# Dilated attention branch reworked to process heads in pairs, with new PSUM placement for scores and outputs

A Trainium2 kernel in Tile, reviewed for correctness before it was run.

## The reference

~~~python
import jax, jax.numpy as jnp
from jax import lax
import numpy as np
D_MODEL = 1024
BATCH = 1
SEQ = 256
DEPTH = 2
HEAD_DIM = 64
A_GROUPS = 4
A_CHUNK = 128
A_GROUP_DIM = 128
A_WIDTH = A_GROUPS * A_GROUP_DIM
B_PATTERNS = ((128, 1), (512, 4), (2048, 16))
B_GROUPS = len(B_PATTERNS)
B_HEADS_PER_GROUP = 4
B_WIDTH = B_GROUPS * B_HEADS_PER_GROUP * HEAD_DIM
B_OUT = B_HEADS_PER_GROUP * HEAD_DIM
B_QBLOCK = 128
C_HEADS = 8
C_WIDTH = C_HEADS * HEAD_DIM
C_QBLOCK = 128
N_BRANCH = 3
SPLIT_A = 2 * A_WIDTH
SPLIT_B = SPLIT_A + 3 * B_WIDTH
SPLIT_C = SPLIT_B + 3 * C_WIDTH
IN_COLS = SPLIT_C + N_BRANCH * D_MODEL
D_FF = 2816
EPS = 1e-6
kernel_name = "hybrid_gated_gmlp_dilated_stickbreaking_block"
def rms_norm(x, g):
    xf = x.astype(jnp.float32)
    y = xf * lax.rsqrt(jnp.mean(xf * xf, axis=-1, keepdims=True) + EPS)
    return (y * g.astype(jnp.float32)).astype(x.dtype)
def layer_norm(x, g, b):
    xf = x.astype(jnp.float32)
    mu = jnp.mean(xf, axis=-1, keepdims=True)
    xc = xf - mu
    y = xc * lax.rsqrt(jnp.mean(xc * xc, axis=-1, keepdims=True) + EPS)
    return (y * g.astype(jnp.float32) + b.astype(jnp.float32)).astype(x.dtype)
def swiglu(h, wi, wo):
    gate, up = jnp.split(h @ wi, 2, axis=-1)
    return (jax.nn.silu(gate) * up) @ wo
def chunked_spatial_gating(z, ln_g, ln_b, w_s, b_s):
    u, v = jnp.split(z, 2, axis=-1)
    v = layer_norm(v, ln_g, ln_b)
    bsz, s = v.shape[0], v.shape[1]
    n_chunks = s // A_CHUNK
    v = v.reshape(bsz, n_chunks, A_CHUNK, A_GROUPS, A_GROUP_DIM)
    causal = jnp.tril(jnp.ones((A_CHUNK, A_CHUNK), dtype=bool))
    w = jnp.where(causal, w_s, 0)
    sv = jnp.einsum('gts,bcsgd->bctgd', w, v) + b_s.T[:, :, None]
    return u * sv.reshape(bsz, s, A_WIDTH)
def dilated_attention(q, k, v):
    bsz, s = q.shape[0], q.shape[1]
    n_blocks = s // B_QBLOCK
    scale = HEAD_DIM ** -0.5
    q_blocks = q.reshape(bsz, n_blocks, B_QBLOCK, B_GROUPS, B_HEADS_PER_GROUP, HEAD_DIM).swapaxes(0, 1)
    starts = jnp.arange(n_blocks) * B_QBLOCK
    def block(args):
        q_blk, start = args
        t = start + jnp.arange(B_QBLOCK)
        outs, maxes, sums = [], [], []
        for g, (window, dil) in enumerate(B_PATTERNS):
            n_keys = window // dil + 1
            idx = t[:, None] - dil * jnp.arange(n_keys)[None, :]
            valid = idx >= 0
            idx = jnp.maximum(idx, 0)
            kg = k[:, :, g][:, idx]
            vg = v[:, :, g][:, idx]
            sc = jnp.einsum('bthd,btjhd->bhtj', q_blk[:, :, g], kg).astype(jnp.float32) * scale
            sc = jnp.where(valid[None, None], sc, -jnp.inf)
            m = jnp.max(sc, axis=-1, keepdims=True)
            p = jnp.exp(sc - m)
            l = jnp.sum(p, axis=-1, keepdims=True)
            o = jnp.einsum('bhtj,btjhd->bhtd', p, vg.astype(jnp.float32)) / l
            outs.append(o)
            maxes.append(m)
            sums.append(l)
        m_all = jnp.stack(maxes)
        wts = jnp.stack(sums) * jnp.exp(m_all - jnp.max(m_all, axis=0, keepdims=True))
        out = jnp.sum(wts * jnp.stack(outs), axis=0) / jnp.sum(wts, axis=0)
        return out.transpose(0, 2, 1, 3).astype(q.dtype)
    out = lax.map(block, (q_blocks, starts))
    return out.swapaxes(0, 1).reshape(bsz, s, B_OUT)
def stick_breaking_attention(q, k, v):
    bsz, s = q.shape[0], q.shape[1]
    n_blocks = s // C_QBLOCK
    scale = HEAD_DIM ** -0.5
    q_blocks = q.reshape(bsz, n_blocks, C_QBLOCK, C_HEADS, HEAD_DIM).swapaxes(0, 1)
    starts = jnp.arange(n_blocks) * C_QBLOCK
    kpos = jnp.arange(s)
    v32 = v.astype(jnp.float32)
    def block(args):
        q_blk, start = args
        t = start + jnp.arange(C_QBLOCK)
        z = jnp.einsum('bthd,bshd->bhts', q_blk, k).astype(jnp.float32) * scale
        causal = kpos[None, :] < t[:, None]
        log_one_minus = jnp.where(causal, jax.nn.log_sigmoid(-z), 0.0)
        after = lax.cumsum(log_one_minus, axis=3, reverse=True) - log_one_minus
        a = jnp.where(causal, jnp.exp(jax.nn.log_sigmoid(z) + after), 0.0)
        o = jnp.einsum('bhts,bshd->bthd', a, v32)
        return o.astype(q.dtype)
    out = lax.map(block, (q_blocks, starts))
    return out.swapaxes(0, 1).reshape(bsz, s, C_WIDTH)
def hybrid_mixer(h, w_in, a_ln_g, a_ln_b, a_ws, a_bs, w_pa, w_pb, w_pc, w_o):
    bsz, s = h.shape[0], h.shape[1]
    proj = h @ w_in
    za, qkv_b, qkv_c, gate_pre = jnp.split(proj, [SPLIT_A, SPLIT_B, SPLIT_C], axis=-1)
    y_a = chunked_spatial_gating(jax.nn.gelu(za), a_ln_g, a_ln_b, a_ws, a_bs)
    qb, kb, vb = [t.reshape(bsz, s, B_GROUPS, B_HEADS_PER_GROUP, HEAD_DIM)
                  for t in jnp.split(qkv_b, 3, axis=-1)]
    y_b = dilated_attention(qb, kb, vb)
    qc, kc, vc = [t.reshape(bsz, s, C_HEADS, HEAD_DIM) for t in jnp.split(qkv_c, 3, axis=-1)]
    y_c = stick_breaking_attention(qc, kc, vc)
    g_a, g_b, g_c = jnp.split(jax.nn.sigmoid(gate_pre), 3, axis=-1)
    merged = g_a * (y_a @ w_pa) + g_b * (y_b @ w_pb) + g_c * (y_c @ w_pc)
    return merged @ w_o
def setup_inputs(seed: int = 0) -> dict:
    key = jax.random.key(seed)
    ks = jax.random.split(key, 24)
    f32 = jnp.float32
    def dense(k, fan_in, fan_out):
        return jax.random.normal(k, (DEPTH, fan_in, fan_out), f32) * fan_in ** -0.5
    def gain(k, n):
        return 1.0 + 0.01 * jax.random.normal(k, (DEPTH, n), f32)
    return {
        "x": jax.random.normal(ks[0], (BATCH, SEQ, D_MODEL), f32),
        "ffn1_pre_g": gain(ks[1], D_MODEL),
        "ffn1_wi": dense(ks[2], D_MODEL, 2 * D_FF),
        "ffn1_wo": dense(ks[3], D_FF, D_MODEL),
        "ffn1_post_g": gain(ks[4], D_MODEL),
        "mix_pre_g": gain(ks[5], D_MODEL),
        "w_in": dense(ks[6], D_MODEL, IN_COLS),
        "a_ln_g": gain(ks[7], A_WIDTH),
        "a_ln_b": 0.01 * jax.random.normal(ks[8], (DEPTH, A_WIDTH), f32),
        "a_ws": jax.random.normal(ks[9], (DEPTH, A_GROUPS, A_CHUNK, A_CHUNK), f32) * A_CHUNK ** -0.5,
        "a_bs": 1.0 + 0.01 * jax.random.normal(ks[10], (DEPTH, A_GROUPS, A_CHUNK), f32),
        "w_pa": dense(ks[11], A_WIDTH, D_MODEL),
        "w_pb": dense(ks[12], B_OUT, D_MODEL),
        "w_pc": dense(ks[13], C_WIDTH, D_MODEL),
        "w_o": dense(ks[14], D_MODEL, D_MODEL),
        "mix_post_g": gain(ks[15], D_MODEL),
        "ffn2_pre_g": gain(ks[16], D_MODEL),
        "ffn2_wi": dense(ks[17], D_MODEL, 2 * D_FF),
        "ffn2_wo": dense(ks[18], D_FF, D_MODEL),
        "ffn2_post_g": gain(ks[19], D_MODEL),
    }
def reference(x, ffn1_pre_g, ffn1_wi, ffn1_wo, ffn1_post_g, mix_pre_g, w_in, a_ln_g, a_ln_b,
              a_ws, a_bs, w_pa, w_pb, w_pc, w_o, mix_post_g, ffn2_pre_g, ffn2_wi, ffn2_wo,
              ffn2_post_g):
    for l in range(DEPTH):
        h = rms_norm(x, ffn1_pre_g[l])
        x = x + 0.5 * rms_norm(swiglu(h, ffn1_wi[l], ffn1_wo[l]), ffn1_post_g[l])
        h = rms_norm(x, mix_pre_g[l])
        y = hybrid_mixer(h, w_in[l], a_ln_g[l], a_ln_b[l], a_ws[l], a_bs[l],
                         w_pa[l], w_pb[l], w_pc[l], w_o[l])
        x = x + rms_norm(y, mix_post_g[l])
        h = rms_norm(x, ffn2_pre_g[l])
        x = x + 0.5 * rms_norm(swiglu(h, ffn2_wi[l], ffn2_wo[l]), ffn2_post_g[l])
    return x
_first_inputs = setup_inputs
def setup_inputs(seed=0):
    import zlib
    import numpy as np
    out = dict(_first_inputs(seed))
    spreads = {}
    factors = {'ffn1_pre_g': 5.431,
     'ffn1_post_g': 8.0,
     'mix_pre_g': 4.333,
     'a_ln_g': 8.0,
     'a_ln_b': 8.0,
     'a_bs': 8.0,
     'mix_post_g': 5.567,
     'ffn2_pre_g': 8.0,
     'ffn2_post_g': 8.0}
    for name, (base, spread) in spreads.items():
        noise = np.random.default_rng([zlib.crc32(name.encode()), seed]).standard_normal(out[name].shape)
        drawn = base * np.exp(spread * noise) if base else spread * noise
        out[name] = __import__('jax').numpy.asarray(drawn.astype(out[name].dtype))
    for name, factor in factors.items():
        out[name] = (out[name] * factor).astype(out[name].dtype)
    return out
_narrow_inputs = setup_inputs
def setup_inputs(seed=0):
    out = dict(_narrow_inputs(seed))
    wider = {'a_ln_g': 8.83,
     'a_ln_b': 9.02,
     'a_bs': 6.19,
     'mix_post_g': 4.34,
     'ffn2_pre_g': 5.66,
     'ffn2_post_g': 8.03}
    for name, times in wider.items():
        mean = out[name].mean()
        out[name] = (mean + times * (out[name] - mean)).astype(out[name].dtype)
    return out
_drawn_inputs = setup_inputs
def setup_inputs(seed=0):
    import zlib
    import numpy as np
    out = dict(_drawn_inputs(seed))
    spreads = {}
    factors = {}
    for name, (base, spread) in spreads.items():
        noise = np.random.default_rng([zlib.crc32(name.encode()), seed]).standard_normal(out[name].shape)
        drawn = base * np.exp(spread * noise) if base else spread * noise
        out[name] = __import__('jax').numpy.asarray(drawn.astype(out[name].dtype))
    for name, factor in factors.items():
        out[name] = (out[name] * factor).astype(out[name].dtype)
    return out
~~~

## The kernel before

This version passed the check below.

~~~python
import numpy as np
import heapq
import concourse.bass as bass
import concourse.tile as tile
from concourse import mybir
from concourse._compat import with_exitstack
from concourse.masks import make_identity
F32 = mybir.dt.float32
F32R = mybir.dt.float32r
BF16 = mybir.dt.bfloat16
AF = mybir.ActivationFunctionType
ALU = mybir.AluOpType
P = 128
DM = 1024
SEQ = 256
DEPTH = 2
DFF = 2816
NT = 2
KD = 8
NCH = DFF // 256
HD = 64
EPS = 1e-6
NEG = -1.0e30
UNITS = 106
NOSYNC = mybir.DependencyInfo(mybir.DependencyClass.NoSync, mybir.DependencyReason.DATA)
HOT = 60
HOT2 = 60
HF = (slice(0, 512), slice(512, 1024))
def f32(ap):
    return ap.bitcast(F32)
class Flag:
    on = False
class Clock:
    def __init__(self):
        self.now, self.ev, self.n, self.busy = 0.0, [], 0, False
    def start(self, co, delay=0.0):
        self.n += 1
        heapq.heappush(self.ev, (self.now + delay, self.n, co))
    def tick(self):
        if self.busy:
            return
        self.busy = True
        while self.ev and self.ev[0][0] <= self.now:
            co = heapq.heappop(self.ev)[2]
            try:
                self.start(co, next(co))
            except StopIteration:
                pass
        self.busy = False
    def pe(self, us):
        self.now += us
        self.tick()
    def until(self, cond):
        while not cond():
            assert self.ev
            self.now = max(self.now, self.ev[0][0])
            self.tick()
@with_exitstack
def trunk(ctx, tc, x, wpk, gains, lnp, wst, bst, consts, out, depth=DEPTH):
    nc = tc.nc
    V, S, G, T = nc.vector, nc.scalar, nc.gpsimd, nc.tensor
    ck = Clock()
    cp = ctx.enter_context(tc.tile_pool(name="cp", bufs=1))
    rp = ctx.enter_context(tc.tile_pool(name="rp", bufs=2))
    sp = ctx.enter_context(tc.tile_pool(name="sp", bufs=4))
    psc = ctx.enter_context(tc.tile_pool(name="psc", bufs=4, space=bass.MemoryType.PSUM))
    pmm = ctx.enter_context(tc.tile_pool(name="pmm", bufs=2, space=bass.MemoryType.PSUM))
    ptr = ctx.enter_context(tc.tile_pool(name="ptr", bufs=2, space=bass.MemoryType.PSUM))
    cnt = [0]
    def nm(s):
        cnt[0] += 1
        return f"{s}_{cnt[0]}"
    def sc_tile(n):
        return psc.tile([P, 512], F32, tag="sc", name=nm(n))
    def tr_tile(n):
        return ptr.tile([P, 512], F32, tag="tr", name=nm(n))
    def w3_tile(n):
        return sp.tile([P, 768], F32, tag="w3", name=nm(n), bufs=4)
    NU = UNITS * depth
    RING = 8
    raws, halves, place = {}, {}, {}
    st_ = {"dma": 0, "pos": 0, "ring": 0, "free": RING}
    lastdma = [None]
    def load(dst, src):
        i = nc.sync.dma_start(dst, src)
        if lastdma[0] is not None:
            tc.add_manual_dep(i.ins, lastdma[0].ins.name, NOSYNC, reason="load order")
        lastdma[0] = i
    def dma_to(n):
        while st_["dma"] < min(n, NU):
            u = st_["dma"]
            t = rp.tile([P, 2048], F32, tag="raw", name=f"raw{u}", bufs=2)
            for q in range(2 if u == 0 else 1):
                c = slice(1024 * q, 1024 * q + 1024) if u == 0 else slice(0, 2048)
                load(t[:, c], wpk[u][:, c])
            raws[u] = t
            st_["dma"] += 1
    def splitter():
        for u in range(NU):
            dma_to(u + 2)
            halves[u] = []
            for q in range(2):
                gate = place.get(u)
                while st_["free"] <= 0 if gate is None else not gate.on:
                    yield 0.2
                    gate = place.get(u)
                if gate is not None:
                    h = sp.tile([P, 1024], F32R, tag="q4", name=f"hi{u}_{q}", bufs=9)
                    lo = sp.tile([P, 1024], F32R, tag="q4", name=f"lo{u}_{q}", bufs=9)
                else:
                    st_["free"] -= 1
                    h = rp.tile([P, 1024], F32R, tag="hi", name=f"hi{u}_{q}", bufs=RING)
                    lo = rp.tile([P, 1024], F32R, tag="lo", name=f"lo{u}_{q}", bufs=RING)
                r = raws[u][:, 1024 * q:1024 * q + 1024]
                S.copy(h, r)
                V.tensor_sub(lo, r, f32(h))
                halves[u].append((h, lo))
                yield 1.2
    def wcols(u, c, n):
        h, lo = halves[u][c // 1024]
        c %= 1024
        return h[:, c:c + n], lo[:, c:c + n]
    def take(n):
        u0 = st_["pos"]
        st_["pos"] += n
        return list(range(u0, u0 + n))
    def have(u, q):
        ck.until(lambda: u in halves and len(halves[u]) > q)
    def release(u):
        if u not in place:
            st_["free"] += 1
    ident = cp.tile([P, P], F32, tag="ident", name="ident")
    make_identity(nc, ident)
    mh = cp.tile([P, 1], F32, tag="mh", name="mh")
    G.memset(mh, -0.5)
    xs = [cp.tile([P, DM], F32, tag=f"x{tt}", name=f"x{tt}") for tt in range(NT)]
    gl = {}
    def gain(i):
        if i not in gl and i < 6 * depth:
            t = sp.tile([P, DM], F32, tag="gain", name=f"gain{i}", bufs=2)
            load(t, gains[i:i + 1, :].broadcast_to([P, DM]))
            gl[i] = t
        return gl.get(i)
    load(xs[0], x[0:P, :])
    gain(0)
    dma_to(1)
    load(xs[1], x[P:SEQ, :])
    dma_to(2)
    mB_ = cp.tile([P, 1152], BF16, tag="mB", name="mB")
    mB = [mB_[:, 768:1152], mB_[:, 0:768]]
    uo = cp.tile([P, 256], F32R, tag="uo", name="uo")
    nU, nO = uo[:, 0:P], uo[:, P:256]
    mC = cp.tile([P, 384], F32, tag="mC", name="mC")
    def load_consts():
        a = w3_tile("cst")
        load(a, consts[:, 0:768])
        V.tensor_copy(mB_[:, 0:768], a)
        a = w3_tile("cst")
        load(a[:, 0:640], consts[:, 768:1408])
        V.tensor_copy(mB_[:, 768:1152], a[:, 0:384])
        V.tensor_copy(uo, a[:, 384:640])
        load(mC, consts[:, 1408:1792])
    hh = cp.tile([P, NT, KD, P], F32R, tag="hh", name="hh")
    hl = cp.tile([P, NT, KD, P], F32R, tag="hl", name="hl")
    hready = [None, None]
    lastpow = [None]
    def rstd_of(s0, s1, mul=1.0):
        r = sp.tile([P, 2], F32, tag="st", name=nm("rs"), bufs=4)
        e = EPS / (mul * mul)
        if s1 is None:
            i = G.tensor_scalar(r[:, 0:1], s0, e, None, op0=ALU.add)
        else:
            i = G.tensor_scalar(r[:, 0:1], s0, s1, e, op0=ALU.add, op1=ALU.add)
        if lastpow[0] is not None:
            tc.add_manual_dep(i.ins, lastpow[0].ins.name, NOSYNC, reason="Pool order")
        lastpow[0] = G.tensor_tensor(r[:, 1:2], r[:, 0:1], mh, op=ALU.pow)
        return r[:, 1:2]
    lasthi = [None]
    def hilo(h_out, l_out, src):
        with tc.high_priority(offset=HOT2):
            lasthi[0] = S.copy(h_out, src)
            V.tensor_sub(l_out, src, f32(h_out))
    def to_T(src, tt, k0, n, h_dst, l_dst):
        tr = tr_tile("tr")
        for k in range(n):
            T.transpose(tr[:, k * P:(k + 1) * P], src[:, k * P:(k + 1) * P], ident)
        ck.pe(0.108 * n)
        v = tr[:, 0:n * P].rearrange("p (k t) -> p k t", t=P)
        hilo(h_dst[:, tt, k0:k0 + n, :], l_dst[:, tt, k0:k0 + n, :], v)
    def prenorm(tt, gi, flag, st=None):
        xn = sp.tile([P, DM], F32, tag="xn", name=nm("xn"), bufs=2)
        st = sp.tile([P, 2], F32, tag="ss", name=nm("ss"), bufs=4)
        for i, h in enumerate(HF):
            with tc.high_priority(offset=HOT):
                q = S.activation(xn[:, h], xs[tt][:, h], AF.Square, scale=DM ** -0.5, accum_out=st[:, i:i + 1])
                if gi == 0 and tt == 1:
                    tc.add_manual_dep(q.ins, lasthi[0].ins.name, NOSYNC, reason="first tile first")
            if i == 0:
                yield 0.6
        r = rstd_of(st[:, 0:1], st[:, 1:2])
        yield 1.7
        gn = gain(gi)
        with tc.high_priority(offset=HOT):
            for h in HF:
                V.scalar_tensor_tensor(xn[:, h], xs[tt][:, h], r, gn[:, h], op0=ALU.mult, op1=ALU.mult)
        yield 1.0
        for i, h in enumerate(HF):
            to_T(xn[:, h], tt, 4 * i, 4, hh, hl)
            yield 0.7
        flag.on = True
    def post_half(acc, yn, st, i, gi, mul):
        gn = gain(gi)
        sq = w3_tile("sq")[:, 0:512]
        with tc.high_priority(offset=HOT):
            S.activation(sq, acc[i], AF.Square, scale=DM ** -0.5 / mul, accum_out=st[:, i:i + 1])
            V.tensor_mul(yn[:, HF[i]], acc[i], gn[:, HF[i]])
    def chain(tt, gi, acc, yn, st, mul, nxt):
        post_half(acc, yn, st, 1, gi, mul)
        r = rstd_of(st[:, 0:1], st[:, 1:2], mul)
        yield 1.5
        for i, h in enumerate(HF):
            with tc.high_priority(offset=HOT):
                V.scalar_tensor_tensor(xs[tt][:, h], yn[:, h], r, xs[tt][:, h], op0=ALU.mult, op1=ALU.add)
            if nxt is None:
                nc.sync.dma_start(out[tt * P:(tt + 1) * P, h], xs[tt][:, h])
        yield 0.7
        if nxt is not None:
            f = Flag()
            hready[tt] = f
            yield from prenorm(tt, nxt, f)
    def mm3(o, ah, al, bh, bl, first, stop, n=512):
        T.matmul(o, ah, bh, start=first, stop=False)
        T.matmul(o, ah, bl, start=False, stop=False)
        T.matmul(o, al, bh, start=False, stop=stop)
        ck.pe(3 * (n / 2400 + 0.003))
    def chunk512(us, tt, rel):
        ck.until(lambda: hready[tt].on)
        ps = pmm.tile([P, 512], F32, tag="mm", name=nm("mm"))
        for k in range(KD):
            u = us[k // 4]
            have(u, k % 4 // 2)
            h, l = wcols(u, (k % 4) * 512, 512)
            mm3(ps, hh[:, tt, k, :], hl[:, tt, k, :], h, l, k == 0, k == KD - 1)
            if rel and k % 2:
                release(u)
        return ps
    def kunit(acc, unit, ah, al, tt, k0, ks, ktot, rel, half_done=None):
        order = [(k, hf) for hf in range(2) for k in range(2)] if half_done else \
                [(k, hf) for k in range(2) for hf in range(2)]
        for i, (k, hf) in enumerate(order):
            have(unit, k)
            h, l = wcols(unit, k * 1024 + hf * 512, 512)
            mm3(acc[hf], ah[:, tt, k0 + k, :], al[:, tt, k0 + k, :], h, l,
                ks + k == 0, ks + k == ktot - 1)
            if half_done and i == 1:
                half_done()
            if rel and (i in (2, 3) if half_done else i % 2):
                release(unit)
    def finish(tt, gi, acc, unit, ah, al, k0, ks, ktot, rel, mul, nxt):
        yn = sp.tile([P, DM], F32, tag="xn", name=nm("yn"), bufs=2)
        st = sp.tile([P, 2], F32, tag="ss", name=nm("ss"), bufs=4)
        kunit(acc, unit, ah, al, tt, k0, ks, ktot, rel, lambda: post_half(acc, yn, st, 0, gi, mul))
        co = chain(tt, gi, acc, yn, st, mul, nxt)
        ck.start(co, 0.2)
        ck.tick()
    def ffn(gi, nxt, first):
        acc = [None, None]
        gT, gf = {}, {}
        always = Flag()
        always.on = True
        for i in (32, 33):
            place[st_["pos"] + i] = always
        def wi(us, j, tt, rel):
            ps = chunk512(us, tt, rel)
            if tt == 0:
                t = sp.tile([P, 2, NT, 2, P], F32R, tag="t4", name=nm("gT"), bufs=5)
                gT[j] = (t[:, 0], t[:, 1])
            f = gf[j, tt] = Flag()
            def co():
                sg = w3_tile("sg")
                S.activation(sg[:, 0:256], ps[:, 0:256], AF.Silu)
                V.tensor_mul(sg[:, 0:256], ps[:, 256:512], sg[:, 0:256])
                yield 4.5 if (j, tt) == (0, 0) else 2.0
                to_T(sg, tt, 0, 2, *gT[j])
                yield 1.0
                f.on = True
            c = co()
            ck.start(c, 0.2)
        def wo(unit, j, tt, rel):
            ck.until(lambda: gf[j, tt].on)
            if acc[tt] is None:
                acc[tt] = [sc_tile("acc"), sc_tile("acc")]
            if j == NCH - 1:
                finish(tt, gi + 1, acc[tt], unit, *gT[j], 0, 2 * j, 2 * NCH, rel, 0.5, nxt)
            else:
                kunit(acc[tt], unit, *gT[j], tt, 0, 2 * j, 2 * NCH, rel)
        ua, ub = take(2), take(2)
        order = ((ua, 0, 0), (ua, 0, 1), (ub, 1, 0), (ub, 1, 1)) if first else \
                ((ua, 0, 0), (ub, 1, 0), (ua, 0, 1), (ub, 1, 1))
        for w, j, tt in order:
            wi(w, j, tt, tt == 1)
        for j in range(2, NCH - 1):
            if j == 3:
                if first:
                    load_consts()
                gain(gi + 1)
                gain(gi + 2)
            uo = take(1)[0]
            wo(uo, j - 2, 0, False)
            wo(uo, j - 2, 1, True)
            us = take(2)
            wi(us, j, 0, False)
            wi(us, j, 1, True)
        us, uo = take(2), take(3)
        for tt in range(NT):
            wi(us, NCH - 1, tt, tt == 1)
            for i in range(3):
                wo(uo[i], NCH - 3 + i, tt, tt == 1)
    def mixer(l, gi, nxt):
        def big(n):
            return sp.tile([P, 1024], F32, tag="q4", name=nm(n), bufs=9)
        ln = sp.tile([P, 2, 512], F32, tag="t4", name=nm("ln"), bufs=5)
        for i in range(2):
            load(ln[:, i, :], lnp[l, i:i + 1, :].broadcast_to([P, 512]))
        ws = sp.tile([P, 4, P], F32, tag="ws", name=nm("ws"), bufs=1)
        load(ws, wst[l].rearrange("p (g t) -> p g t", g=4))
        G.affine_select(out=ws, in_=ws, pattern=[[0, 4], [1, P]], compare_op=ALU.is_ge,
                        fill=0.0, base=0, channel_multiplier=-1)
        bs = sp.tile([P, 4], F32, tag="bs", name=nm("bs"), bufs=1)
        load(bs, bst[l])
        def yt(n):
            return tuple(sp.tile([P, NT, n, P], F32R, tag="t4", name=nm("yT"), bufs=5) for _ in range(2))
        yT = {"A": yt(4)}
        t = sp.tile([P, 2, NT, 2, P], F32R, tag="t4", name=nm("yT"), bufs=5)
        yT["B"] = (t[:, 0], t[:, 1])
        yT["C"] = yt(4)
        u_ = big("u").rearrange("p (t c) -> p t c", t=2)
        v_ = big("v").rearrange("p (t c) -> p t c", t=2)
        yA = [Flag(), Flag()]
        last_gelu = [None]
        def branchA(tt, ps):
            last_gelu[0] = S.activation(v_[:, tt, :], ps, AF.Gelu_apprx_tanh)
            yield 1.0
            v = v_[:, tt, :]
            st = sp.tile([P, 8], F32, tag="bn", name=nm("bn"), bufs=2)
            V.bn_stats(st[:, 0:6], v)
            V.bn_aggr(st[:, 6:8], st[:, 0:6])
            r = rstd_of(st[:, 7:8], None)
            yield 2.2
            V.tensor_scalar(v, v, st[:, 6:7], r, op0=ALU.subtract, op1=ALU.mult)
            V.tensor_mul(v, v, ln[:, 0, :])
            V.tensor_add(v, v, ln[:, 1, :])
            yield 6.0
            tr = tr_tile("sv")
            for g in range(4):
                T.matmul(tr[:, g * P:(g + 1) * P], ws[:, g, :], v[:, g * P:(g + 1) * P],
                         start=True, stop=True)
            ck.pe(0.87)
            yield 0.2
            for g in range(4):
                sl = slice(g * P, (g + 1) * P)
                V.scalar_tensor_tensor(u_[:, tt, sl], tr[:, sl], bs[:, g:g + 1], u_[:, tt, sl],
                                       op0=ALU.add, op1=ALU.mult)
            yield 3.0
            to_T(u_[:, tt, :], tt, 0, 4, *yT["A"])
            yA[tt].on = True
        ua, ub = take(2), take(2)
        for tt in range(NT):
            ps = chunk512(ua, tt, tt == 1)
            S.activation(u_[:, tt, :], ps, AF.Gelu_apprx_tanh)
            ps = chunk512(ub, tt, tt == 1)
            ck.start(branchA(tt, ps), 0.2)
        def qk(us, qscale):
            t = big("qk").rearrange("p (c t) -> p c t", c=4)
            for half in range(2):
                ps = sc_tile("qk")
                for cb in (2 * half, 2 * half + 1):
                    o = ps[:, (cb % 2) * 256:(cb % 2) * 256 + 256].rearrange("p (t c) -> p t c", t=2)
                    for k in range(KD):
                        have(us[k // 4], k % 4 // 2)
                        h, lo = wcols(us[k // 4], (k % 4) * 512 + cb * P, P)
                        mm3(o, h, lo, hh[:, :, k, :], hl[:, :, k, :], k == 0, k == KD - 1, 256)
                        if cb == 3 and k % 2:
                            release(us[k // 4])
                q = ps.rearrange("p (c t) -> p c t", c=2)
                if half:
                    S.copy(t[:, 2:4, :], q)
                elif qscale == 1.0:
                    V.tensor_copy(t[:, 0:2, :], q)
                else:
                    V.tensor_scalar(t[:, 0:2, :], q, qscale, None, op0=ALU.mult)
            return t
        qkB = [qk(take(2), 1.0) for _ in range(3)]
        ck.until(lambda: last_gelu[0] is not None)
        pre = S.preload_act_table_set("natural_log_exp_and_others")
        tc.add_manual_dep(pre.ins, last_gelu[0].ins.name, NOSYNC, reason="table order")
        vB = sp.tile([P, NT, 768], F32, tag="vB", name=nm("vB"), bufs=1)
        us = take(2)
        for tt in range(NT):
            S.copy(vB[:, tt, 0:512], chunk512(us, tt, tt == 1))
        u = take(1)[0]
        for tt in range(NT):
            ps = pmm.tile([P, 512], F32, tag="mm", name=nm("mmv"))
            for k in range(KD):
                have(u, k // 4)
                h, lo = wcols(u, k * 256, 256)
                mm3(ps[:, 0:256], hh[:, tt, k, :], hl[:, tt, k, :], h, lo, k == 0, k == KD - 1, 256)
                if tt == 1 and k % 4 == 3:
                    release(u)
            S.copy(vB[:, tt, 512:768], ps[:, 0:256])
        acts = []
        def act(*a, **k):
            i = S.activation(*a, **k)
            if not acts:
                tc.add_manual_dep(i.ins, pre.ins.name, NOSYNC, reason="table order")
            acts.append(i)
        doneB, doneC = Flag(), Flag()
        def softmax(scs, tt):
            w = 384 * (tt + 1)
            p = w3_tile("pB")[:, 0:w]
            st = sp.tile([P, 5], F32, tag="stB", name=nm("stB"), bufs=4)
            c = 0
            for i, sc in enumerate(scs):
                n = sc.shape[-1]
                V.tensor_tensor_reduce(out=p[:, c:c + n], in0=sc, in1=mB[tt][:, c:c + n], scale=HD ** -0.5,
                                       scalar=st[:, 0:1] if i else NEG, op0=ALU.add, op1=ALU.max,
                                       accum_out=st[:, i:i + 1])
                c += n
            i = len(scs) - 1
            G.tensor_scalar(st[:, 2:3], st[:, i:i + 1], -1.0, None, op0=ALU.mult)
            yield 0.5 + w * 0.00105
            act(p, p, AF.Exp, bias=st[:, 2:3], accum_out=st[:, 3:4])
            yield 0.5 + w * 0.00085
            V.reciprocal(st[:, 4:5], st[:, 3:4])
            V.tensor_scalar(p, p, st[:, 4:5], None, op0=ALU.mult)
            yield 0.4 + w * 0.0006
            return p
        def transp3(p, step, dst, on_act):
            tr = tr_tile("trB")
            for g in range(3):
                T.transpose(tr[:, g * P:(g + 1) * P], p[:, g * step:g * step + P], ident)
            ck.pe(0.33)
            src = tr[:, 0:384].rearrange("p (g t) -> p g t", g=3)
            if on_act:
                S.copy(dst, src)
            else:
                V.tensor_copy(dst, src)
        def branchB():
            for i in range(4):
                r0, pr = 64 * (i % 2), i // 2
                rs = slice(r0, r0 + 64)
                s0 = tr_tile("s0B")
                for g in range(3):
                    T.matmul(s0[:, g * P:g * P + P], qkB[g][rs, pr, 0:P], qkB[g][rs, 2 + pr, 0:P],
                             start=True, stop=True)
                ck.pe(0.66)
                s1 = [sc_tile("s1B"), sc_tile("s1B")[:, 0:256]]
                for g in range(3):
                    T.matmul(s1[g // 2][:, g % 2 * 256:g % 2 * 256 + 256], qkB[g][rs, pr, P:256], qkB[g][rs, 2 + pr, :],
                             start=True, stop=True)
                ck.pe(1.3)
                p0 = yield from softmax([s0[:, 0:384]], 0)
                pa = w3_tile("paB").rearrange("p (g t) -> p g t", g=3)
                transp3(p0, P, pa[:, :, 0:P], True)
                p1 = yield from softmax(s1, 1)
                pb = w3_tile("pbB")[:, 0:384].rearrange("p (g t) -> p g t", g=3)
                transp3(p1, 256, pa[:, :, P:256], True)
                transp3(p1[:, P:], 256, pb, False)
                yield 1.0
                av = tr_tile("avB")[rs, 0:256]
                for g in range(3):
                    c = (g * 4 + i) * HD
                    T.matmul(av, vB[:, 0, c:c + HD], pa[:, g, :], start=g == 0, stop=False)
                for g in range(3):
                    c = (g * 4 + i) * HD
                    T.matmul(av[:, P:256], vB[:, 1, c:c + HD], pb[:, g, :], start=False, stop=g == 2)
                ck.pe(1.95)
                hilo(yT["B"][0][rs, :, pr, :], yT["B"][1][rs, :, pr, :],
                     av.rearrange("p (t c) -> p t c", t=2))
                yield 1.0
            doneB.on = True
        def branchC():
            for hp in range(4):
                qt, pp = qkC[hp // 2], hp % 2
                zp = [sc_tile("z"), sc_tile("z")]
                for r in range(2):
                    rs = slice(64 * r, 64 * r + 64)
                    T.matmul(zp[r][:, 0:256], qt[rs, 2 + pp, 0:P], qt[rs, pp, :], start=True, stop=True)
                    T.matmul(zp[r][:, 256:384], qt[rs, 2 + pp, P:256], qt[rs, pp, P:256],
                             start=True, stop=True)
                ck.pe(1.3)
                yield 0.2
                z = sp.tile([P, 768], F32, tag="xn", name=nm("zC"), bufs=2).rearrange("p (r c) -> p r c", r=2)
                e = sp.tile([P, 768], F32, tag="xn", name=nm("eC"), bufs=2).rearrange("p (r c) -> p r c", r=2)
                for r in range(2):
                    V.tensor_add(z[:, r, :], zp[r][:, 0:384], mC)
                yield 1.1
                act(e, z, AF.Abs)
                yield 0.8
                act(e, e, AF.Exp, scale=-1.0)
                yield 0.8
                act(e, e, AF.Ln, bias=1.0)
                yield 1.2
                V.scalar_tensor_tensor(e, z, 0.0, e, op0=ALU.max, op1=ALU.add)
                yield 1.2
                sh = sp.tile([P, 2, 384], F32R, tag="sh", name=nm("sh"), bufs=1)
                sl = sp.tile([P, 2, 384], F32R, tag="sl", name=nm("sl"), bufs=1)
                hilo(sh, sl, e)
                yield 1.2
                cu = [sc_tile("cu").rearrange("p (r t) -> p r t", r=2),
                      sc_tile("cu")[:, 0:256].rearrange("p (r t) -> p r t", r=2)]
                T.matmul(cu[0], nU, sh[:, :, 0:256], start=True, stop=False)
                T.matmul(cu[0], nU, sl[:, :, 0:256], start=False, stop=False)
                T.matmul(cu[0][:, :, P:256], nO, sh[:, :, 256:384], start=False, stop=False)
                T.matmul(cu[0][:, :, P:256], nO, sl[:, :, 256:384], start=False, stop=True)
                T.matmul(cu[1], nU, sh[:, :, 256:384], start=True, stop=False)
                T.matmul(cu[1], nU, sl[:, :, 256:384], start=False, stop=True)
                ck.pe(0.87)
                yield 0.2
                V.tensor_add(z[:, :, 0:256], cu[0], z[:, :, 0:256])
                V.tensor_add(z[:, :, 256:384], cu[1], z[:, :, 256:384])
                yield 1.1
                act(e, z, AF.Exp)
                yield 1.2
                av = tr_tile("avC")
                for r in range(2):
                    rs = slice(64 * r, 64 * r + 64)
                    c = slice((2 * hp + r) * HD, (2 * hp + r + 1) * HD)
                    T.matmul(av[rs, 0:256], vC[:, 0, c], e[:, r, 0:256], start=True, stop=False)
                    T.matmul(av[rs, P:256], vC[:, 1, c], e[:, r, 256:384], start=False, stop=True)
                ck.pe(1.3)
                hilo(yT["C"][0][:, :, hp, :], yT["C"][1][:, :, hp, :],
                     av[:, 0:256].rearrange("p (t c) -> p t c", t=2))
                yield 0.5
            doneC.on = True
        qkC = [qk(take(2), HD ** -0.5) for _ in range(2)]
        ck.start(branchB(), 1.0)
        vC = big("vC").rearrange("p (t c) -> p t c", t=2)
        us = take(2)
        for tt in range(NT):
            S.copy(vC[:, tt, :], chunk512(us, tt, tt == 1))
        ck.start(branchC(), 1.0)
        gt = []
        gain(gi + 1)
        gain(gi + 2)
        for c in range(6):
            us = take(2)
            t = big("gate").rearrange("p (t c) -> p t c", t=2)
            for tt in range(NT):
                ps = chunk512(us, tt, tt == 1)
                if tt:
                    S.copy(t[:, tt, :], ps)
                else:
                    V.tensor_copy(t[:, tt, :], ps)
            gt.append(t)
        ck.until(lambda: doneB.on and doneC.on and yA[0].on and yA[1].on)
        for c in range(6):
            i = S.activation(gt[c], gt[c], AF.Sigmoid)
            tc.add_manual_dep(i.ins, acts[-1].ins.name, NOSYNC, reason="table order")
        m = [big("mg"), big("mg")]
        spare = [Flag(), Flag()]
        for i in range(2):
            place[st_["pos"] + 9 + i] = spare[i]
        def mT(tt, f):
            yield 1.4
            for i in range(2):
                to_T(m[tt][:, HF[i]], tt, 4 * i, 4, hh, hl)
                yield 1.2
            f.on = True
            spare[1].on = spare[1].on or tt == 1
        for bi, (b, n) in enumerate((("A", 2), ("B", 1), ("C", 2))):
            us = take(n)
            for tt in range(NT):
                acc = [sc_tile("pj"), sc_tile("pj")]
                def merge(hf):
                    g = gt[2 * bi + hf][:, tt, :]
                    o = m[tt][:, HF[hf]]
                    if bi == 0:
                        V.tensor_mul(o, acc[hf], g)
                    else:
                        V.tensor_mul(g, acc[hf], g)
                        V.tensor_add(o, o, g)
                for j, u in enumerate(us):
                    kunit(acc, u, *yT[b], tt, 2 * j, 2 * j, 2 * n, tt == 1,
                          (lambda: merge(0)) if j == n - 1 else None)
                merge(1)
                if bi == 2:
                    f = Flag()
                    hready[tt] = f
                    ck.start(mT(tt, f), 0.5)
            if bi == 1:
                spare[0].on = True
        us = take(4)
        for tt in range(NT):
            f = hready[tt]
            ck.until(lambda: f.on)
            acc = [sc_tile("wo"), sc_tile("wo")]
            for j in range(3):
                kunit(acc, us[j], hh, hl, tt, 2 * j, 2 * j, KD, tt == 1)
            finish(tt, gi + 1, acc, us[3], hh, hl, 6, 6, KD, tt == 1, 1.0, nxt)
    ck.start(splitter(), 7.0)
    for tt in range(NT):
        hready[tt] = Flag()
        co = prenorm(tt, 0, hready[tt])
        ck.start(co, 4.0 + 6 * tt)
    warm = tr_tile("warm")
    for i in range(10):
        T.matmul(warm[:, 0:P], ident, ident, start=True, stop=True)
    for l in range(depth):
        b = 6 * l
        ffn(b, b + 2, l == 0)
        mixer(l, b + 2, b + 4)
        ffn(b + 4, b + 6 if l + 1 < depth else None, False)
    while ck.ev:
        ck.until(lambda: not ck.ev)
def pack(inp):
    units = []
    def put_cols(w):
        for q in range(2):
            units.append(w[512 * q:512 * q + 512].reshape(4, P, 512).transpose(1, 0, 2).reshape(P, 2048))
    def put_rows(w):
        for q in range(w.shape[0] // 256):
            units.append(w[256 * q:256 * q + 256].reshape(2, P, 1024).transpose(1, 0, 2).reshape(P, 2048))
    def ffn(wi, wo):
        def c(j):
            put_cols(np.concatenate([wi[:, 256 * j:256 * j + 256], wi[:, DFF + 256 * j:DFF + 256 * j + 256]], 1))
        def o(j):
            put_rows(wo[256 * j:256 * j + 256])
        c(0)
        c(1)
        for j in range(2, NCH - 1):
            o(j - 2)
            c(j)
        c(NCH - 1)
        for j in range(NCH - 3, NCH):
            o(j)
    for l in range(DEPTH):
        ffn(inp["ffn1_wi"][l], inp["ffn1_wo"][l])
        w = inp["w_in"][l]
        put_cols(w[:, 0:512])
        put_cols(w[:, 512:1024])
        q, k, v = 1024, 1024 + 768, 1024 + 1536
        for g in range(3):
            put_cols(np.concatenate([w[:, q + 256 * g:q + 256 * g + 256], w[:, k + 256 * g:k + 256 * g + 256]], 1))
        put_cols(w[:, v:v + 512])
        units.append(w[:, v + 512:v + 768].reshape(8, P, 256).transpose(1, 0, 2).reshape(P, 2048))
        q, k, v = 3328, 3328 + 512, 3328 + 1024
        for g in range(2):
            put_cols(np.concatenate([w[:, q + 256 * g:q + 256 * g + 256], w[:, k + 256 * g:k + 256 * g + 256]], 1))
        put_cols(w[:, v:v + 512])
        for c in range(6):
            put_cols(w[:, 4864 + 512 * c:4864 + 512 * c + 512])
        put_rows(inp["w_pa"][l])
        put_rows(inp["w_pb"][l])
        put_rows(inp["w_pc"][l])
        put_rows(inp["w_o"][l])
        ffn(inp["ffn2_wi"][l], inp["ffn2_wo"][l])
    assert len(units) == UNITS * DEPTH
    return np.ascontiguousarray(np.stack(units))
def const_block():
    t = np.arange(P)[:, None]
    c = np.zeros((P, 1792), np.float32)
    for tt, o in ((1, 0), (0, 768)):
        n = (tt + 1) * P
        s = np.arange(n)[None, :]
        d = t + tt * P - s
        ok = [(d >= 0) & (d <= 128), (d >= 0) & (d % 4 == 0), (d >= 0) & (d % 16 == 0)]
        c[:, o:o + 3 * n] = np.where(np.concatenate(ok, 1), 0.0, NEG)
    j = np.arange(P)[None, :]
    c[:, 1152:1280] = np.where(t >= j, -1.0, 0.0)
    c[:, 1280:1408] = -1.0
    c[:, 1408:1536] = np.where(t < j, 0.0, NEG)
    c[:, 1664:1792] = c[:, 1408:1536]
    return c
def kernel(**inputs):
    import concourse.bacc as bacc
    from concourse.bass_utils import run_bass_kernel_spmd
    inp = {k: np.asarray(v) for k, v in inputs.items()}
    gains = np.stack([inp[n][l] for l in range(DEPTH) for n in
                      ("ffn1_pre_g", "ffn1_post_g", "mix_pre_g", "mix_post_g", "ffn2_pre_g", "ffn2_post_g")])
    arrays = {
        "x": np.ascontiguousarray(inp["x"].reshape(SEQ, DM)),
        "wpk": pack(inp),
        "gains": np.ascontiguousarray(gains),
        "lnp": np.ascontiguousarray(np.stack([inp["a_ln_g"], inp["a_ln_b"]], 1)),
        "wst": np.ascontiguousarray(inp["a_ws"].transpose(0, 3, 1, 2).reshape(DEPTH, P, 512)),
        "bst": np.ascontiguousarray(inp["a_bs"].transpose(0, 2, 1)),
        "consts": const_block(),
    }
    nc = bacc.Bacc("TRN2", target_bir_lowering=False, num_devices=1)
    args = [nc.dram_tensor(n, a.shape, F32, kind="ExternalInput").ap() for n, a in arrays.items()]
    out = nc.dram_tensor("out", (SEQ, DM), F32, kind="ExternalOutput").ap()
    with tile.TileContext(nc) as tc:
        trunk(tc, *args, out)
    r = run_bass_kernel_spmd(nc, [arrays], core_ids=[0])
    return r.results[0]["out"].reshape(1, SEQ, DM)
~~~

## The change

The dilated-attention coroutine now handles two heads per trip. It interleaves their 64-row score matmuls over the two halves of the PE array, and their 64-column value matmuls over the two halves of the output partitions. First-block scores move to the `sc` PSUM tag, and the last third of the second-block scores moves to the `tr` tag. Both heads collect in one `avB` bank, so a single hi/lo split writes all 128 partitions of `yT["B"]`.

~~~diff
--- before.py
+++ after.py
@@ -445,39 +445,47 @@
                 S.copy(dst, src)
             else:
                 V.tensor_copy(dst, src)
         def branchB():
-            for i in range(4):
-                r0, pr = 64 * (i % 2), i // 2
-                rs = slice(r0, r0 + 64)
-                s0 = tr_tile("s0B")
+            for pr in range(2):
+                rs = [slice(64 * r, 64 * r + 64) for r in range(2)]
+                s0 = [sc_tile("s0B") for _ in range(2)]
                 for g in range(3):
-                    T.matmul(s0[:, g * P:g * P + P], qkB[g][rs, pr, 0:P], qkB[g][rs, 2 + pr, 0:P],
-                             start=True, stop=True)
+                    for r in range(2):
+                        T.matmul(s0[r][:, g * P:g * P + P], qkB[g][rs[r], pr, 0:P], qkB[g][rs[r], 2 + pr, 0:P],
+                                 start=True, stop=True)
                 ck.pe(0.66)
-                s1 = [sc_tile("s1B"), sc_tile("s1B")[:, 0:256]]
+                pa, p0 = [], []
+                for r in range(2):
+                    p = yield from softmax([s0[r][:, 0:384]], 0)
+                    t = w3_tile("paB").rearrange("p (g t) -> p g t", g=3)
+                    transp3(p, P, t[:, :, 0:P], True)
+                    pa.append(t)
+                s1 = [[sc_tile("s1B"), tr_tile("s1B")[:, 0:256]] for _ in range(2)]
                 for g in range(3):
-                    T.matmul(s1[g // 2][:, g % 2 * 256:g % 2 * 256 + 256], qkB[g][rs, pr, P:256], qkB[g][rs, 2 + pr, :],
-                             start=True, stop=True)
+                    for r in range(2):
+                        T.matmul(s1[r][g // 2][:, g % 2 * 256:g % 2 * 256 + 256], qkB[g][rs[r], pr, P:256],
+                                 qkB[g][rs[r], 2 + pr, :], start=True, stop=True)
                 ck.pe(1.3)
-                p0 = yield from softmax([s0[:, 0:384]], 0)
-                pa = w3_tile("paB").rearrange("p (g t) -> p g t", g=3)
-                transp3(p0, P, pa[:, :, 0:P], True)
-                p1 = yield from softmax(s1, 1)
-                pb = w3_tile("pbB")[:, 0:384].rearrange("p (g t) -> p g t", g=3)
-                transp3(p1, 256, pa[:, :, P:256], True)
-                transp3(p1[:, P:], 256, pb, False)
-                yield 1.0
-                av = tr_tile("avB")[rs, 0:256]
+                pb = w3_tile("pbB").rearrange("p (r g t) -> p r g t", r=2, g=3)
+                for r in range(2):
+                    p = yield from softmax(s1[r], 1)
+                    transp3(p, 256, pa[r][:, :, P:256], True)
+                    transp3(p[:, P:], 256, pb[:, r], False)
+                    yield 0.5
+                yield 0.5
+                av = tr_tile("avB")
                 for g in range(3):
-                    c = (g * 4 + i) * HD
-                    T.matmul(av, vB[:, 0, c:c + HD], pa[:, g, :], start=g == 0, stop=False)
+                    for r in range(2):
+                        c = (g * 4 + 2 * pr + r) * HD
+                        T.matmul(av[rs[r], 0:256], vB[:, 0, c:c + HD], pa[r][:, g, :], start=g == 0, stop=False)
                 for g in range(3):
-                    c = (g * 4 + i) * HD
-                    T.matmul(av[:, P:256], vB[:, 1, c:c + HD], pb[:, g, :], start=False, stop=g == 2)
+                    for r in range(2):
+                        c = (g * 4 + 2 * pr + r) * HD
+                        T.matmul(av[rs[r], P:256], vB[:, 1, c:c + HD], pb[:, r, g, :], start=False, stop=g == 2)
                 ck.pe(1.95)
-                hilo(yT["B"][0][rs, :, pr, :], yT["B"][1][rs, :, pr, :],
-                     av.rearrange("p (t c) -> p t c", t=2))
+                hilo(yT["B"][0][:, :, pr, :], yT["B"][1][:, :, pr, :],
+                     av[:, 0:256].rearrange("p (t c) -> p t c", t=2))
                 yield 1.0
             doneB.on = True
         def branchC():
             for hp in range(4):
~~~

## The check

The check is the build for the chip, then a run in the instruction-level simulator with its race detector on. The run must end, and the outputs must be finite and agree with the reference within bounds. The ways it can end:

A. it passes
B. a data race: two accesses to the same memory (SBUF, PSUM or DRAM) that nothing orders, a PSUM bank conflict among them
C. a semaphore race: a wait that different increments can meet, or an increment or clear that is not ordered with a wait and can change what the wait sees
D. deadlock or hang: instructions wait on each other for ever, whether the build finds the cycle, the simulator stops, or the run times out
E. NaN or inf turns up in an output or on the way
F. wrong values: finite, but they differ from the reference by more than the check allows
G. a read of memory that was never written or still holds another tile's data, or an access out of bounds
H. the build refuses the kernel: no space, an operand or instruction that the hardware rules do not allow, or a check of the builder such as low-precision accumulation
I. the chip stops the program with an error

## The review, before the run

The main risk is slot exhaustion, because the pair holds more tiles at once while `branchC` and the main stream interleave with it. Each tag is counted below in emission order. If the live tiles never exceed `bufs` in that order, code-order first writes cannot deadlock.

**`tr` (2 slots).** `s1 = [[sc_tile("s1B"), tr_tile("s1B")[:, 0:256]] for _ in range(2)]` takes both slots.
- No yield lies between the s1 matmuls and both `tensor_tensor_reduce` calls of head 0, and `ck.pe` inside a coroutine does not tick because `busy` is set. So `s1[0][1]` is dead before anything else can be emitted.
- From then on `s1[1][1]` is live plus one `trB`, or one `avC`. Each of those is written and read within one step, so the peak is 2.
- `branchA` (`sv`, `to_T`) takes roughly 15 µs of clock and ends during the three `qkB` projections, before `branchB` starts.

**`sc` (4 slots).** `s0` takes 2 and falls to 1 after the first reduce. `s1` takes 2 only after both `s0` tiles were read. `branchC` holds at most 2, since `zp` is read before `cu` exists. The peak is 4. `qkC` precedes `ck.start(branchB(), 1.0)`, and `pj` follows the wait on `doneB` and `doneC`.

**`w3` (4 slots).** At the second `softmax(s1[r], 1)` the live tiles are `pa[0]`, `pa[1]`, `pb` and the new `p`, which is exactly 4. Head 0's `p` has its last reader, `transp3(p[:, P:], ...)`, emitted before that. `sg`, `sq` and `cst` belong to phases that are over. The next pair starts after the `avB` matmuls are emitted.

**`q4`, `t4`.** The allocation sites are unchanged. The coroutine's modelled time falls from about 50 to about 40 µs, so `qkB` dies earlier relative to the gate tiles. `t4` needs A 2 + B 1 + C 2 = 5 once `ln` is dead.

**PSUM accumulation.** This is the place that deserves the least trust. `av[rs[0], 0:256]` and `av[rs[1], 0:256]` are two groups open at once in one bank, and each begins with `start=g == 0`.
- The Trainium skill's PSUM page says a starting matmul clears written bits only over the bank and the 32-partition quadrants it writes, and that groups in different quadrants of one bank are independent.
- Head 0 covers quadrants 0–1 and head 1 covers 2–3, so neither start disturbs the other. The later `av[rs[r], P:256]` matmuls find their bits set and add.
- A model that cleared the bank on all partitions would give wrong sums here.

**Row tiles.** The interleaved K=64 matmuls of s0 and s1 sit on rows 0–63 and 64–127. The two heads always write different tiles, hence different banks. The M=64 value matmuls share a bank but write disjoint partitions.

**Indices.**
- `c = (g * 4 + 2 * pr + r) * HD` equals the old `(g * 4 + i) * HD`.
- `s1[r][g // 2][:, g % 2 * 256 ...]` gives widths 512 and 256, matching `mB[1]` in `softmax`.
- `pb` is 2·3·128 = 768 wide. Its slice `pb[:, r]` is `[P, 3, 128]`, matching the source in `transp3`.
- `p[:, P:]` at step 256 ends at 768.
- `yT["B"][0][:, :, pr, :]` is `[P, 2, 128]`, as is the rearranged `av`.

**Uninitialised reads.** `s0` is read in 0:384 only, all written. `avB` is read in 0:256 on all 128 partitions, written by the two heads. `pa` and `pb` are complete before the value matmuls.

**Ordering and numerics.** All accesses go through tiles, so Tile orders them. In `hilo`, the vector read of `av` depends on the scalar copy's output, so the two engines do not read the bank together. The manual dependencies still point backwards in emission order. The arithmetic per head is unchanged.

Chances: A 0.88, B 0.02, C 0.01, D 0.04, E 0.01, F 0.02, G 0.01, H 0.01, I 0.00.

Forecast: A

## The result

The version passed the check. It also gave the right result on a Trainium2 chip.

## Why

The version passed the simulator check and gave the right result on a Trainium2 chip. No runs with parts left out are shown, so the explanation rests on the code and on counts.

**The shared output bank.** `av = tr_tile("avB")` now carries two accumulation groups that are open together, because the loop over `r` is innermost and both heads use `start=g == 0`. Head 0 writes partitions 0–63 and head 1 writes 64–127. The Trainium skill's page "PSUM — Partial Sum Buffer" states that a starting matmul clears written bits only in the quadrants it writes. Head 1's start therefore leaves head 0's bits set, and head 0's `g == 1` matmul adds. Had both groups lain in one pair of quadrants at other columns, head 1's start would have cleared head 0's bits. On a chip, head 0's `g == 1` product would then have overwritten its `g == 0` product: finite, wrong numbers (not run).

**Scores in separate banks.** The score matmuls of the two heads contract over rows 0–63 and rows 64–127. Each `s0[r]` and each `s1[r][g // 2]` is its own tile, and a 512-column F32 tile fills one bank. Two heads packed into one score bank would have put different row tiles into the same bank and quadrants.

**Where `s1` is taken.** The old code wrote `s1` before the first-block softmax. The new code writes it after both `transp3(p, P, t[:, :, 0:P], True)` calls, and that place matters because `s1` now takes both `tr` slots.

Suppose it had stayed early. In code order the `s1` matmuls come first and hold both `tr` slots. The `trB` transposes for `paB` come next and want one. The reductions that read `s1` come last. The transposes would wait for a slot that only those reductions free. The reductions write new `pB` tiles of tag `w3`, whose first write must follow that of `paB`. The `paB` write waits for the transposes, which closes a cycle (not run).

In the printed order, head 0's reductions are emitted in the same step as the `s1` matmuls. One `tr` slot then serves each later `trB` or `avC`, while `s1[1][1]` keeps the other.

**Full tags.**
- `sc`: two tiles of `branchB` plus two of `branchC` make four of four. Both `s0` tiles have their reader emitted before `s1` is written.
- `w3`: at the last softmax of a pair, `pa[0]`, `pa[1]`, `pb` and the new `p` make four of four. This works because head 0's `p` has its last readers, the transposes of `transp3(p[:, P:], 256, pb[:, r], False)`, emitted before head 1's second-block `p` is first written.
- `q4`: two `qkC`, one `vC` and six gates make nine of nine once `u`, `v` and the three `qkB` tiles are dead. The last read of `qkB` is emitted after about 19 µs of yields. The fourth gate is first written after about 47 µs of main-stream matmul time on the builder's clock.

**The merged evacuation.** `hilo(yT["B"][0][:, :, pr, :], ...)` splits all 128 partitions in one call, after both heads have written columns 0–255. The subtraction reads the copy's output, so scalar and vector engines do not read the bank together.

The evidence does not show how close any tag came to stalling. It also does not show whether the pairing saved time, since no timing is shown.

## On a chip

A simulator pass leaves open whether the chip keeps the two interleaved groups of `avB` apart by quadrant. The Trainium skill's PSUM page says that a mistake of this kind raises no error, and that writes from different row tiles of one tiling mode into one bank and quadrant at the same time raise a collision error or, for one or two columns, give silently wrong sums. The chip run's right result speaks for this version on both points, for the run made.

## The review in hindsight

The forecast was right. The step that decided it was the quadrant argument: "Head 0 covers quadrants 0–1 and head 1 covers 2–3, so neither start disturbs the other." It named the one place where the change puts two open groups into one bank and closed it with the measured rule.

The slot counts for `sc`, `tr` and `w3` were worked out in emission order, and they hold. All three come out exactly full.

One point was thinner than the rest. For `q4` the review said that the allocation sites are unchanged and that `qkB` dies earlier relative to the gate tiles. It did not count the nine slots or set the last `qkB` read against the fourth gate. The count supports the conclusion, so nothing turned on it.

## What to carry to other kernels

When a change makes a loop handle two items at once, recount every tag at the point where most tiles are live, in emission order and with the other coroutines' tiles included. If a tile takes the last slot of a tag, check that its reader does not need another tile whose first write waits for that same tag. Before interleaving two accumulation groups that each begin with a start in one PSUM bank, check that they write different 32-partition quadrants.
